# A change to a kernel

A Trainium2 kernel in Tile. Each change is traced through the code before it is run; then its result is given, and at the end why.

## The inputs

From the reference program:

~~~python
D_MODEL = 1024
BATCH = 1
SEQ = 1024
DEPTH = 4
GRID_W = 64
CTX_LEN = 256
N_MIXERS = 3
HEAD_DIM = 64
MIX_WIDTH = D_MODEL
A_HEADS = 16
A_KV_HEADS = 4
A_GROUP = A_HEADS // A_KV_HEADS
A_IN = A_HEADS * HEAD_DIM + 2 * A_KV_HEADS * HEAD_DIM + MIX_WIDTH
B_HEADS = MIX_WIDTH // HEAD_DIM
WIN_H = 8
WIN_W = 16
B_IN = 3 * B_HEADS * HEAD_DIM + MIX_WIDTH
C_HEADS = MIX_WIDTH // (2 * HEAD_DIM)
C_V_DIM = 2 * HEAD_DIM
C_IN = 2 * C_HEADS * 2 * HEAD_DIM + C_HEADS * C_V_DIM + MIX_WIDTH
N_A = (DEPTH + 2) // 3
N_B = (DEPTH + 1) // 3
N_C = DEPTH // 3
Q_BLOCK = 128
QB_ROWS = Q_BLOCK // GRID_W
ROPE_BASE = 10000.0
EPS = 1e-6
NEG_INF = -1e30
kernel_name = "hybrid_dit_interleaved_gqa_na_diff"
_drawn_inputs = setup_inputs
def setup_inputs(seed: int = 0) -> dict:
    key = jax.random.key(seed)
    ks = jax.random.split(key, 28)
    f32 = jnp.float32
    def nrm(k, shape, scale):
        return jax.random.normal(k, shape, f32) * scale
    def gain(k, shape):
        return 1.0 + 0.02 * jax.random.normal(k, shape, f32)
    d_in = D_MODEL ** -0.5
    d_mix = MIX_WIDTH ** -0.5
    return {
        "x": nrm(ks[0], (BATCH, SEQ, D_MODEL), 1.0),
        "c": nrm(ks[1], (BATCH, D_MODEL), 1.0),
        "ctx": nrm(ks[2], (BATCH, CTX_LEN, D_MODEL), 1.0),
        "c_ctx": nrm(ks[3], (D_MODEL,), 1.0),
        "norm_g": gain(ks[4], (DEPTH, D_MODEL)),
        "ada_w": nrm(ks[5], (DEPTH, D_MODEL, 3 * D_MODEL), 0.5 * d_in),
        "ada_b": nrm(ks[6], (DEPTH, 3 * D_MODEL), 0.01),
        "a_w_in": nrm(ks[7], (N_A, D_MODEL, A_IN), d_in),
        "a_q_g": gain(ks[8], (N_A, HEAD_DIM)),
        "a_k_g": gain(ks[9], (N_A, HEAD_DIM)),
        "a_w_out": nrm(ks[10], (N_A, MIX_WIDTH, D_MODEL), d_mix),
        "b_w_in": nrm(ks[11], (N_B, D_MODEL, B_IN), d_in),
        "b_q_g": gain(ks[12], (N_B, HEAD_DIM)),
        "b_k_g": gain(ks[13], (N_B, HEAD_DIM)),
        "b_rpb": nrm(ks[14], (N_B, B_HEADS, 2 * WIN_H - 1, 2 * WIN_W - 1), 0.1),
        "b_w_out": nrm(ks[15], (N_B, MIX_WIDTH, D_MODEL), d_mix),
        "c_w_in": nrm(ks[16], (N_C, D_MODEL, C_IN), d_in),
        "c_q_g": gain(ks[17], (N_C, HEAD_DIM)),
        "c_k_g": gain(ks[18], (N_C, HEAD_DIM)),
        "c_lam_q1": nrm(ks[19], (N_C, HEAD_DIM), 0.1),
        "c_lam_k1": nrm(ks[20], (N_C, HEAD_DIM), 0.1),
        "c_lam_q2": nrm(ks[21], (N_C, HEAD_DIM), 0.1),
        "c_lam_k2": nrm(ks[22], (N_C, HEAD_DIM), 0.1),
        "c_subln_g": gain(ks[23], (N_C, C_V_DIM)),
        "c_w_out": nrm(ks[24], (N_C, MIX_WIDTH, D_MODEL), d_mix),
    }
def setup_inputs(seed=0):
    import zlib
    import numpy as np
    out = dict(_drawn_inputs(seed))
    spreads = {}
    factors = {'norm_g': 8.0,
     'ada_b': 7.758,
     'a_q_g': 8.0,
     'a_k_g': 8.0,
     'b_q_g': 8.0,
     'b_k_g': 8.0,
     'b_rpb': 8.0,
     'c_q_g': 8.0,
     'c_k_g': 8.0,
     'c_lam_q1': 8.0,
     'c_lam_k1': 8.0,
     'c_lam_q2': 8.0,
     'c_lam_k2': 8.0,
     'c_subln_g': 8.0}
    for name, (base, spread) in spreads.items():
        noise = np.random.default_rng([zlib.crc32(name.encode()), seed]).standard_normal(out[name].shape)
        drawn = base * np.exp(spread * noise) if base else spread * noise
        out[name] = __import__('jax').numpy.asarray(drawn.astype(out[name].dtype))
    for name, factor in factors.items():
        out[name] = (out[name] * factor).astype(out[name].dtype)
    return out
~~~

## The kernel

This version passes the check below. Parts that the changes do not touch are left out, as marked.

~~~python
import math
from contextlib import ExitStack
import numpy as np
import concourse.bass as bass
import concourse.tile as tile
from concourse import mybir
from concourse.masks import make_identity
from concourse._compat import with_exitstack
F32 = mybir.dt.float32
F32R = mybir.dt.float32r
BF16 = mybir.dt.bfloat16
AF = mybir.ActivationFunctionType
ALU = mybir.AluOpType
AX = mybir.AxisListType
PSUM = bass.MemoryType.PSUM
DRAM = bass.MemoryType.DRAM
P = 128
D = 1024
KT = D // P
SEQ = 1024
CTX = 256
TOK = SEQ + CTX
HD = 64
GRID_W = 64
ROWS = SEQ // GRID_W
WIN_H, WIN_W = 8, 16
# ... lines 27 to 35 left out
def shape_constants():
    t = np.arange(SEQ).reshape(ROWS, GRID_W // BCOL, BCOL).transpose(1, 0, 2).ravel()
# ... lines 38 to 42 left out
    cr, sr, cc, sc = np.cos(ang_r), np.sin(ang_r), np.cos(ang_c), np.sin(ang_c)
    rope = np.stack([np.concatenate([cr, cr, cc, cc], 1), np.concatenate([sr, -sr, sc, -sc], 1)]).astype(np.float32)
    cs = np.clip(col - WIN_W // 2, 0, GRID_W - WIN_W)
    rs = np.clip(row - WIN_H // 2, 0, ROWS - WIN_H)
    nc_ = GRID_W - WIN_W + 1
    sel = np.zeros((NSEL, SEQ), np.float32)
    pen = np.full((NSEL, SEQ), -1e30, np.float32)
    for i in range(nc_):
        sel[i] = cs == i
# ... lines 52 to 60 left out
class Net:
    def __init__(self, ctx, tc, ins, out, depth):
        self.tc, self.nc, self.ins, self.out, self.depth = tc, tc.nc, ins, out, depth
        nc = self.nc
        self.sb = ctx.enter_context(tc.tile_pool(name="sb", bufs=1))
# ... lines 66 to 72 stand in the diff
        self.n += 1
        return f"{s}_{self.n}"
    def slot(self, shape, dt=F32, name="g"):
        w = int(np.prod(shape[1:]))
        assert w <= 1024
        if w <= 512:
            t = self.sb.tile([P, 512], dt, tag="h", name=self.uid(name), bufs=self.HALVES)
        else:
            t = self.sb.tile([P, 1024], dt, tag="g", name=self.uid(name), bufs=self.WHOLES)
        t = t[: shape[0], :w]
        if len(shape) == 3:
            t = t.rearrange("p (a b) -> p a b", b=shape[2])
        elif len(shape) == 4:
            t = t.rearrange("p (a b c) -> p a b c", b=shape[2], c=shape[3])
        return t
    def small(self, shape, tag, bufs, dt=F32):
        return self.sb.tile(shape, dt, tag=tag, name=self.uid(tag), bufs=bufs)
    def pa(self, name="pa"):
        return self.ps.tile([P, 1024], F32, tag="pa", name=self.uid(name), bufs=2)
    def pb(self, name="pb"):
        return self.ps.tile([P, 512], F32, tag="pb", name=self.uid(name), bufs=4)
    def dram(self, shape, dt=F32, name="d"):
        n = self.uid(name)
        return self.dr.tile(shape, dt, tag=n, name=n, bufs=1)
    def dma(self, out, in_):
        if out.dtype == F32R:
            out = out.bitcast(F32)
        if in_.dtype == F32R:
            in_ = in_.bitcast(F32)
        self.nc.sync.dma_start(out, in_)
    def round_act(self, out, in_, scale=1.0):
        self.nc.scalar.activation(out, in_, AF.Copy, scale=scale)
# ... lines 105 to 108 left out
    def rsqrt(self, ss, n, scale, extra=None):
# ... lines 110 to 120 left out
    def consts(self):
        nc, sb, ins = self.nc, self.sb, self.ins
        c = lambda shape, name, dt=F32: sb.tile(shape, dt, tag=name, name=name, bufs=1)
        self.ident = c([P, P], "ident")
        make_identity(nc, self.ident)
        self.ones = c([P, P], "ones")
# ... lines 127 to 144 left out
        rows = c([n + m, P], "cols")
# ... lines 146 to 157 left out
    def ada_product(self, acc, w, k, h):
        j = k % 4
        self.nc.tensor.matmul(
# ... lines 161 to 165 left out
            tile_position=(0, 32 * j),
        )
    def ada_columns(self, l, part, rows):
        nc = self.nc
        col = self.small([P, KT, 2], "col", 2)
        for h, pt in enumerate(self.transposed(rows)):
            nc.vector.tensor_reduce(
                out=col[:, h * 4 : h * 4 + 4],
                in_=pt.rearrange("p k (j s) -> p k s j", s=32)[:, :, 0:2, :],
                axis=AX.X,
# ... lines 176 to 196 left out
    def ada_steps(self, l, parts=(0, 1, 2)):
# ... lines 198 to 202 left out
        st = {}
# ... lines 204 to 206 left out
        def mult(part, h):
            acc = self.pb("ada")
# ... lines 209 to 215 left out
        def spread(part):
            if part < 2:
                self.ada_columns(l, part, st["rows"])
            else:
                self.ada_gates(l, st["rows"])
# ... lines 221 to 279 left out
    def weight_stream(self, w, c0):
# ... lines 281 to 284 left out
        def high(a):
            parts[a] = [self.slot([P, 2, 512], F32R, n) for n in ("whi", "wlo")]
            self.round_pool(parts[a][0], raw[a])
# ... lines 288 to 291 left out
    def weight_blocks(self, w, c0):
        f, loads, highs, lows = self.weight_stream(w, c0)
        return f, loads, [lambda a=a, b=b: (a(), b()) for a, b in zip(highs, lows)]
    def weight_steps(self, w, c0):
        f, loads, splits = self.weight_blocks(w, c0)
# ... lines 297 to 300 left out
        ps = self.pa("proj").rearrange("p (t c) -> p t c", c=512)
# ... lines 302 to 373 left out
        ps = self.pb("zT")[:, :n]
# ... lines 375 to 389 left out
    def z_steps(self, pair, groups):
        order = [(b, g) for b in range(4) for g in groups]
# ... lines 392 to 401 left out
    def run_blocks(self, w, blocks, early):
        last = {}
        pinned = lambda f: self.in_order(f, last, (self.nc.tensor.engine,))
        late = []
        clock = 0.0
        nxt = self.first_w
        for i, (c0, steps) in enumerate(blocks):
            wop = nxt
            loads, splits = [], []
            if i + 1 < len(blocks):
                nxt, loads, splits = self.weight_blocks(w, blocks[i + 1][0])
# ... lines 413 to 430 left out
        for _, g in late:
            pinned(g)
    class Heads:
        def __init__(self, net, name, n=8, swap=False):
            self.net = net
            self.t = net.dram([n, 2, HD, TOK], F32R, name)
            self.n, self.swap = n, swap
        def ap(self, i, part, t0, ap):
            part = 1 - part if self.swap else part
            return bass.AP(
                tensor=self.t.tensor, offset=self.t.offset + (i * 2 + part) * HD * TOK + t0, ap=ap
            )
        def write(self, src, part, nb, t0, n):
            for e in range(2):
                self.net.dma(
                    self.ap(e, part, t0, [[TOK, HD], [4 * HD * TOK, nb], [1, n]]), src[e * HD : (e + 1) * HD]
                )
        def one(self, i, part, t0, n, heads=1):
            return self.ap(i, part, t0, [[TOK, HD]] + [[2 * HD * TOK, heads]] * (heads > 1) + [[1, n]])
        def both(self, i, t0, n):
            return self.ap(i, 1 if self.swap else 0, t0, [[TOK, 2 * HD], [1, n]])
        def twice(self, dst, i, part, t0, n):
            for e in range(2):
                self.net.dma(dst[e * HD : (e + 1) * HD], self.one(i, part, t0, n))
    def load_k(self, scr, i, n):
        nc = self.nc
        kc = self.slot([P, 2, n, CTX], F32R, "kc")
# ... lines 458 to 460 left out
        nc.gpsimd.memset(kc[HD : HD + 1, 1].bitcast(F32), 1.0)
        out = []
        for h in range(n):
            k1 = self.slot([P, SEQ], F32R, "k1")
            k2 = self.slot([HD + 1, SEQ], F32R, "k2")
            self.dma(k1, scr.both(i + h, 0, SEQ))
            self.dma(k2[0:HD], scr.one(i + h, 0, 0, SEQ))
            nc.gpsimd.memset(k2[HD : HD + 1].bitcast(F32), 1.0)
            out.append(((k1, k2), kc[:, :, h, :]))
        return out
    @staticmethod
    def k_op(K, which, kt):
        lat, kc = K
        if kt < 8:
            return lat[which][:, kt * P : (kt + 1) * P]
        return kc[:, which, (kt - 8) * P : (kt - 7) * P]
    def load_q(self, scr, heads, t0, n):
        q1 = self.slot([P, 2, n], F32R, "q1")
        q2 = self.slot([HD + 1, 2, n], F32R, "q2")
        for hh, i in enumerate(heads):
            scr.twice(q1[:, hh, :], i, 0, t0, n)
        self.dma(q2[0:HD], scr.one(heads[0], 1, t0, n, heads=2))
        return q1, q2
    class Mixed:
        def __init__(self, net):
            self.net, self.t = net, {}
        def block(self, b, g):
            key = (b, g) if g < 2 else (b // 2, g)
            if key not in self.t:
                self.t[key] = self.net.slot([P, 2, 512] if g < 2 else [P, 4, CTX], name="og")
            return self.t[key] if g < 2 else self.t[key][:, (b % 2) * 2 : (b % 2) * 2 + 2, :]
        def get(self, pair, g):
            return self.block(pair // 2, g)[:, pair % 2, :]
    def inverse(self, s, n):
        nc = self.nc
        r = self.slot([P, n], name="r0")
        nc.scalar.activation(r, s, AF.Ln)
        nc.scalar.activation(r, r, AF.Exp, scale=-1.0)
        nc.gpsimd.tensor_tensor(s, s, r, op=ALU.mult)
        nc.vector.scalar_tensor_tensor(out=r, in0=s, scalar=-2.0, in1=r, op0=ALU.add, op1=ALU.mult)
        return r
    class Unit:
        pass
    def softmax_unit(self, qscr, heads, Ks, vsrc, og, pair, t0, n, kts, finish):
        nc = self.nc
        u = self.Unit()
        nq = n // P
        lat = [kt for kt in kts if kt < 8]
        st = {}
        def load():
            st["q"] = self.load_q(qscr, heads, t0, n)
# ... lines 512 to 534 stand in the diff
                out=st["mm"], in_=st["M"][:, : 2 * nq, : 3 if lat else 1], axis=AX.X, op=ALU.max
            )
        def rows():
            w = 2 * nq
            pt = self.pb("mT")
            nc.tensor.transpose(pt[:w, :P], st["mm"], self.ident)
            mr = self.small([32, P], "mr", 2, F32R)
            nc.scalar.activation(mr[:w], pt[:w, :P], AF.Copy, scale=-1.0)
            d = st["q"][1][HD : HD + 1].rearrange("o h q -> o (h q)")
            nc.scalar.dma_start(d.bitcast(F32), mr[:w].bitcast(F32))
        def scores(j, kt):
            q1, q2 = st["q"]
            if n == 512:
                ps = self.pa("st").rearrange("p (h q) -> p h q", h=2)
            else:
                ps = self.pb("st").rearrange("p (h q) -> p h q", h=2)
            for hh in range(2):
                K = st["K"][hh]
                nc.tensor.matmul(ps[:, hh, :], self.k_op(K, 0, kt), q1[:, hh, :], start=True, stop=False)
                nc.tensor.matmul(
                    ps[:, hh, :], self.k_op(K, 1, kt)[0 : HD + 1], q2[:, hh, :], start=False, stop=True
                )
            p = self.slot([P, 2, n], name="p")
# ... lines 558 to 588 stand in the diff
        def pv(j, kt):
            p, v = st["p", j], st["v"]
            if j == 0:
                st["o"] = self.pb("o")[:, :n]
            for hh in range(2):
                nc.tensor.matmul(
                    st["o"][hh * HD : (hh + 1) * HD, :],
                    v(hh, kt),
                    p[:, hh, :],
                    start=j == 0,
                    stop=j == N - 1,
                    tile_position=(0, hh * HD),
                )
            side = int(j > 0 and j >= N - 2)
            eng = nc.gpsimd if side == 0 else nc.vector
            if ("acc", side) not in st:
                st["acc", side] = p
# ... lines 606 to 620 stand in the diff
            starts.append(t)
            t += len(u.scores) // 2
        ev = []
        c, i = t, 0
        for u, g in reversed(list(zip(units, starts))):
            if c >= g - self.LEAD:
                c, i = g - self.LEAD - 1, len(self.SLOTS) - 1
            for m in reversed(u.maxima):
                ev.append((c + self.SLOTS[i], m))
                c, i = (c, i - 1) if i else (c - 1, len(self.SLOTS) - 1)
            ev.append((min(c, g - self.LEAD - 6) - 1.5, u.load))
            n = len(u.scores) // 2
            ev.append((g - self.LEAD - 1 + 0.3, u.whole))
            ev.append((g - self.LEAD + 0.17, u.rows))
# ... lines 635 to 649 stand in the diff
            ev.append((t - 7, load))
            ev.append((t - 2.95, prepare))
            for tl in tiles:
                for name, o in offsets.items():
                    f = getattr(tl, name, None)
                    if f is not None:
                        ev.append((t + o, f))
                t += 1
        for lo, hi, steps in extra:
            for i, x in enumerate(steps):
                ev.append((t * (lo + (hi - lo) * (i + 0.5) / len(steps)), x))
        last = {}
        return [(e, lambda f=f: self.in_order(f, last)) for e, f in sorted(ev, key=lambda e: e[0])]
    def queue(self, f):
        self.in_order(f, self.loads, (self.nc.sync.engine,))
    def in_order(self, f, last, engines=None):
# ... lines 666 to 670 left out
        for i in nc.cur_bb.bb.instructions[seen:]:
            if i.engine not in engines:
                continue
            if i.engine in last:
                self.tc.add_manual_dep(
# ... lines 676 to 678 left out
                    reason="order",
                )
            last[i.engine] = i.name
    def out_proj(self, l, wop, steps, og, tiles):
        nc = self.nc
        last = l == self.depth - 1
        gts, late = {}, []
        self.new_h()
        new = {t: self.block_rows(self.out, t) if last else self.dram([P, D], name="xres") for t in tiles}
        def load(h, t):
            s = 0 if t < 8 else 1
            cs = slice(h * 512, h * 512 + 512)
# ... lines 691 to 702 left out
        def split(t, blocks, ot):
            g, o = t // 4, (t % 4) * P
            for b in blocks:
                a = og.block(b, g)[:, :, o : o + P]
# ... lines 707 to 709 left out
        def products(ps, h, ot, ks):
            for k in ks:
                for j, (a, b) in enumerate(self.PROD):
# ... lines 713 to 715 left out
        def parts():
            return [self.slot([P, KT, P], F32R, "ogt") for _ in range(2)]
# ... lines 718 to 725 left out
        for i, (h, t) in enumerate(work):
            cs = slice(h * 512, h * 512 + 512)
            if i < len(steps):
                steps[i]()
            if i + 1 < len(work):
                start(i + 1)
            if i + 2 < len(work):
                ready.append(load(*work[i + 2]))
# ... lines 734 to 743 stand in the diff
            nc.vector.tensor_tensor(y, ps, gts[0 if t < 8 else 1][:, cs], op=ALU.mult)
            nc.gpsimd.tensor_tensor(x, x, y, op=ALU.add)
            self.dma(new[t][..., cs], x)
            if h == 0 or last:
                continue
            xn = self.slot([P, D], name="xn")
            self.norm_rows(xn, full)
            late.append((xn, t))
            if i == len(work) - 4:
                self.first_w, loads, splits = self.weight_blocks(*self.first_block(l + 1))
                for x in loads:
                    x()
        self.pending = [
            lambda xn=xn, tt=tt: self.modulate(self.transposed(xn), tt, self.mod[l + 1]) for xn, tt in late
# ... lines 758 to 766 left out
    def rope_tables(self, g):
# ... lines 768 to 771 left out
        for i in range(2):
            t = self.slot([P, 8, HD], name="rope")
            self.queue(lambda: self.dma(t, self.ins["rope"][i].rearrange("(t p) d -> p t d", p=P)))
            self.in_order(
                lambda: nc.gpsimd.tensor_tensor(t, t, gb.unsqueeze(1).to_broadcast([P, 8, HD]), op=ALU.mult),
                self.order,
            )
            tabs.append(t)
        return tabs, gb
    def layer_a(self, l, j, need_ctx, extra):
# ... lines 782 to 784 left out
        groups = range(3 if need_ctx else 2)
        og = self.og
        vt = []
        def vkeep(ps, tp):
            if tp % 2 == 0:
# ... lines 790 to 796 stand in the diff
        blocks = [(1024, self.pair_steps(qk))]
        for b in range(2):
            q = [(slice(0, 512), self.proj_qk(qscr[b], *qtab))]
            blocks.append((b * 512, self.pair_steps(q, 5 if need_ctx else 4)))
        for b in range(2):
            blocks.append((1536 + b * 512, self.z_steps(4 * b, groups)))
        cache = {}
        units = []
        def kget(g):
            if g not in cache:
                cache[g] = self.load_k(kscr, g, 1)
            return cache[g] * 2
        for g in range(4):
            def vsrc(g=g):
                return lambda hh, kt: vt[kt // 4][:, kt % 4, g * HD : (g + 1) * HD]
            todo = [(c * 512, 512, list(range(10)), pr) for c in range(2) for pr in range(2)]
            if need_ctx:
                todo += [(SEQ, CTX, [8, 9], pr) for pr in range(2)]
            for t0, n, kts, pr in todo:
                units.append(
                    self.softmax_unit(
                        qscr[g // 2], [g % 2 * 4 + 2 * pr + x for x in range(2)], lambda g=g: kget(g), vsrc, og,
                        2 * g + pr, t0, n, kts, self.finish_plain,
# ... lines 820 to 822 left out
        return og
# ... lines 824 to 838 left out
        self.dma(dst, bass.AP(tensor=tab.tensor, offset=tab.offset + h * RLEN + o, ap=[[32, 16], [1, 8], [1, TSPAN]]))
    MROW = HD + NSEL
    def window_tiles(self, i):
# ... lines 842 to 844 left out
        self.win[i] = [[self.slot([P, SEQ], F32R, n) for n in ("q2", "k2")] for _ in range(2)]
        for m, n in enumerate(("sel", "pen")):
            raw = self.slot([P, SEQ], name="raw")
# ... lines 848 to 853 left out
    def head_b(self, q, k, i0, tab, h0, vsrc, og, pair, need_ctx):
        nc = self.nc
        R, SC = self.MROW, HD**-0.5
        st = {}
        def load():
            win = self.window_tiles(pair % 2)
            for hh in range(2):
                q1 = self.slot([P, SEQ], F32R, "q1")
                k1 = self.slot([P, SEQ], F32R, "k1")
                q2, k2 = win[hh]
                self.dma(k1, k.both(i0 + hh, 0, SEQ))
                self.dma(q1, q.both(i0 + hh, 0, SEQ))
                self.dma(k2[0:HD], k.one(i0 + hh, 0, 0, SEQ))
                self.dma(q2[0:HD], q.one(i0 + hh, 0, 0, SEQ))
                st[hh] = (q1, q2, k1, k2)
            c = self.slot([P, 4, CTX], F32R, "kc")
# ... lines 870 to 875 stand in the diff
                self.load_bias(T[:, hh, :], tab, h0 + hh)
            st["raw"] = T
            if need_ctx:
                qc = self.slot([P, 2, CTX], F32R, "qc")
                for h in range(2):
                    self.dma(qc[:, h, :], q.both(i0 + h, SEQ, CTX))
                st["qc"] = qc
            st["v"] = vsrc()
        def prepare():
            T = st["raw"]
            st["T"] = self.slot([P, 2, 3 * P], name="biasb")
            for hh in range(2):
                nc.gpsimd.tensor_scalar(
# ... lines 889 to 892 left out
                    scalar1=1.0, scalar2=0.0, op0=ALU.mult, op1=ALU.add,
                )
        def value(o, ops):
            for m, (b, p) in enumerate(ops):
                for hh in range(2):
                    nc.tensor.matmul(
# ... lines 899 to 906 stand in the diff
            nb, n = len(blocks), len(blocks) * P
            g, i = j // 4, j % 4
            qs = slice(j * P, (j + 1) * P)
            d = {}
            def scores():
                c = st["c"]
                pc = self.pb("sc").rearrange("p (h k) -> p h k", h=2)
# ... lines 914 to 920 stand in the diff
                c0 = (blocks[0] - j + 1) * P
                ps = self.pa("st").rearrange("p (h k) -> p h k", h=2)[:, :, :n]
                for hh in range(2):
                    q1, q2, k1, k2 = st[hh]
                    nc.tensor.matmul(ps[:, hh, :], q1[:, qs], k1[:, ks], start=True, stop=False)
                    nc.tensor.matmul(ps[:, hh, :], q2[0:R, qs], k2[0:R, ks], start=False, stop=True)
                x = self.slot([P, 2, 3 * P], name="p")[:, :, :n]
                ml = self.small([P, 2], "ml", 4)
                for hh in range(2):
                    nc.vector.tensor_tensor_reduce(
                        out=x[:, hh, :], in0=ps[:, hh, :], in1=st["T"][:, hh, c0 : c0 + n], scale=1.0,
                        scalar=-3e38, op0=ALU.add, op1=ALU.max, accum_out=ml[:, hh : hh + 1],
# ... lines 933 to 935 left out
                d["x"], d["m"], d["pc"] = x, m, pc
            def exps():
                m, pc, x = d["m"], d["pc"], d["x"]
                both = self.slot([P, 2, 2, CTX], name="pc")
                d["xc"], d["tc"] = both[:, 0], both[:, 1]
                s = d["s"] = self.small([P, 2, 2], "sm", 4)
                for a, b, e in ((d["xc"], pc, 0), (x, x, 1)):
                    for hh in range(2):
                        nc.scalar.activation(
                            a[:, hh, :], b[:, hh, :], AF.Exp, scale=SC, bias=m[:, hh : hh + 1],
                            accum_out=s[:, hh, e : e + 1],
                        )
            def sums():
                s = d["s"]
# ... lines 950 to 958 stand in the diff
                    for m in range(2):
                        s = slice(m * P, (m + 1) * P)
                        nc.tensor.transpose(turned[:, hh, s], d["xc"][:, hh, s], self.ident)
                nc.scalar.activation(d["tc"], turned, AF.Copy)
                d["tl"] = self.slot([P, 2, 3 * P], name="ptl")[:, :, :n]
                turned = self.pa("pT").rearrange("p (h k) -> p h k", h=2)
                for hh in range(2):
                    for m in range(nb):
                        s = slice(m * P, (m + 1) * P)
                        nc.tensor.transpose(turned[:, hh, s], d["x"][:, hh, s], self.ident)
                nc.vector.tensor_copy(d["tl"], turned[:, :, :n])
            def products():
# ... lines 971 to 979 stand in the diff
            t = self.Tile()
            d = {}
            def scores():
                c, qc = st["c"], st["qc"]
                pc = d["pc"] = self.pa("sc").rearrange("p (a k) -> p a k", k=CTX)
                for hh in range(2):
                    for i in range(2):
# ... lines 987 to 993 stand in the diff
            def exps():
                x = d["x"] = self.slot([P, 4, CTX], name="p")
                s = d["s"] = self.small([P, 4], "sc", 2)
                for a in range(4):
                    nc.scalar.activation(
                        x[:, a, :], d["pc"][:, a, :], AF.Exp, scale=SC, bias=d["m"][:, a : a + 1],
                        accum_out=s[:, a : a + 1],
# ... lines 1001 to 1008 stand in the diff
                    for m in range(2):
                        for i in range(2):
                            nc.tensor.transpose(
                                turned[:, hh, m, i * P : (i + 1) * P],
                                d["x"][:, hh * 2 + i, m * P : (m + 1) * P],
                                self.ident,
                            )
                d["t"] = self.slot([P, 2, 2, CTX], name="pt")
                nc.scalar.activation(d["t"], turned, AF.Copy)
# ... lines 1018 to 1024 stand in the diff
    def layer_b(self, l, j, need_ctx, extra):
        ins, nc = self.ins, self.nc
        w = ins["b_w_in"][j]
        groups, pairs = range(3 if need_ctx else 2), 5 if need_ctx else 4
        gains = []
        for g in (ins["b_q_g"][j : j + 1], ins["b_k_g"][j : j + 1]):
            gc = self.small([P, 1], "gcol", 2)
            self.queue(lambda: self.dma(gc, bass.AP(tensor=g.tensor, offset=g.offset, ap=[[0, 2], [1, HD], [1, 1]])))
            gains.append(gc)
        kscr = [self.Heads(self, "k", swap=True) for _ in range(2)]
        qscr = [self.Heads(self, "q") for _ in range(2)]
        vscr = [self.dram([TOK, 512], name="v") for _ in range(2)]
        whole = lambda f, n: self.pair_steps([(slice(0, 512), f)], n)
        blocks = []
        for b in range(2):
            blocks.append((1024 + b * 512, whole(self.proj_qk(kscr[b], None, gains[1]), 5)))
            blocks.append((b * 512, whole(self.proj_qk(qscr[b], None, gains[0]), pairs)))
            blocks.append((2048 + b * 512, whole(self.proj_rows(vscr[b]), 5)))
        for b in range(2):
            blocks.append((3072 + b * 512, self.z_steps(4 * b, groups)))
        tab = []
        self.in_order(lambda: self.queue(lambda: tab.append(self.bias_table(ins["b_rpb"][j]))), self.order)
        tab = tab[0]
        og = self.og
        self.win = {}
        cache = {}
        def vget(b):
            if b not in cache:
                cache[b] = []
                for t0, n in GROUPS:
                    s = self.slot([P, n, 256], name="vl")
                    cs = slice(b % 2 * 256, b % 2 * 256 + 256)
                    self.dma(s, vscr[b // 2][t0 * P : (t0 + n) * P, cs].rearrange("(t p) c -> p t c", p=P))
                    cache[b].append(s)
            return cache[b]
        heads = []
        for b in range(4):
            for pr in range(2):
                def vsrc(b=b, pr=pr):
                    vt = vget(b)
                    return lambda hh, kt: vt[kt // 4][:, kt % 4, (2 * pr + hh) * HD : (2 * pr + hh + 1) * HD]
                heads.append(
                    self.head_b(
                        qscr[b // 2], kscr[b // 2], b % 2 * 4 + 2 * pr, tab, 4 * b + 2 * pr, vsrc, og,
# ... lines 1069 to 1075 stand in the diff
        nc, ins = self.nc, self.ins
        v = self.slot([P, 4, HD], name="lam")
        for i, n in enumerate(("c_lam_q1", "c_lam_k1", "c_lam_q2", "c_lam_k2")):
            a = ins[n]
            ap = bass.AP(tensor=a.tensor, offset=a.offset + j * HD, ap=[[0, P], [1, HD]])
            self.queue(lambda: self.dma(v[:, i, :], ap))
        prod = self.slot([P, 2, HD], name="lamp")
        nc.vector.tensor_tensor(prod, v[:, 0::2, :], v[:, 1::2, :], op=ALU.mult)
        s = self.small([P, 2], "lams", 1)
        nc.vector.tensor_reduce(out=s, in_=prod, axis=AX.X, op=ALU.add)
        nc.scalar.activation(s, s, AF.Exp)
        lam = self.small([P, 1], "lam", 1)
        nc.vector.scalar_tensor_tensor(
            out=lam, in0=s[:, 0:1], scalar=init, in1=s[:, 1:2], op0=ALU.add, op1=ALU.subtract
# ... lines 1090 to 1092 left out
    def head_c(self, q, k, i0, vsrc, gain, og, pair, need_ctx):
        nc = self.nc
        SC = HD**-0.5
        st = {}
# ... lines 1097 to 1111 stand in the diff
                    self.dma(qc[:, h, :], q.both(i0 + h, SEQ, CTX))
            for m in range(2):
                st["ctx", m] = (qc[:, m, :] if need_ctx else None, c[:, m, :], c[:, 2 + m, :])
            st["v"] = vsrc()
        def prepare():
            pass
        def group(g, nq):
            st["s", g] = self.small([P, 4, 2], "cs", 6)
            st["ss", g] = self.small([P, 16], "ss", 6)[:, :nq]
            st["o", g] = self.slot([P, 4, P], name="ol")[:, :nq]
# ... lines 1122 to 1128 stand in the diff
            nc.vector.scalar_tensor_tensor(
                out=r, in0=r, scalar=self.lam, in1=S[:, :, 0], op0=ALU.mult, op1=ALU.mult
            )
            return r
        def combine(a, b, r):
            nc.gpsimd.tensor_scalar(out=b, in0=b, scalar1=r, scalar2=0.0, op0=ALU.mult, op1=ALU.add)
            nc.gpsimd.tensor_tensor(a, a, b, op=ALU.add)
        def value(g, i, ops):
            o = self.pb("o")[:, :P]
            for m, (p, kt) in enumerate(ops):
                nc.tensor.matmul(o, p, st["v"](kt), start=m == 0, stop=m == len(ops) - 1)
# ... lines 1140 to 1143 left out
        def gate(g, nq):
            st["rstd", g] = self.rsqrt(st["ss", g], nq, 1.0 / P, extra=st["s", g][:, :nq, 0])
        def scale(g, nq):
            oo = st["o", g]
            for i in range(nq):
                nc.scalar.activation(oo[:, i, :], oo[:, i, :], AF.Copy, scale=st["rstd", g][:, i : i + 1])
        def finish(g, nq):
            n = nq * P
            pt = self.pb("oT")[:, :n]
            for i in range(nq):
                nc.tensor.transpose(pt[:, i * P : (i + 1) * P], st["o", g][:, i, :], self.ident)
            a = og.get(pair, g)
            nc.vector.scalar_tensor_tensor(out=a, in0=pt, scalar=gain, in1=a, op0=ALU.mult, op1=ALU.mult)
        def last(t, g, nq):
            t.gate, t.scale, t.finish = lambda: gate(g, nq), lambda: scale(g, nq), lambda: finish(g, nq)
        def tile(j):
# ... lines 1160 to 1162 left out
            def near():
                if i == 0:
                    group(g, 4)
                pc = d["pc"] = self.pb("sc").rearrange("p (m k) -> p m k", m=2)
# ... lines 1167 to 1171 left out
            def scores(m):
                mx = d["mx"]
                ps = d["ps", m] = self.pa("st")
                for c in range(2):
                    sl = slice(c * 512, c * 512 + 512)
# ... lines 1177 to 1182 left out
            def exps(m):
                mx, pc = d["mx"], d["pc"]
# ... lines 1185 to 1196 left out
            def sums():
                s, xc = d["s"], d["xc"]
                x0, x1 = d["x", 0], d["x", 1]
                S = st["s", g][:, i : i + 1, :]
                nc.vector.tensor_tensor(S[:, 0], s[:, :, 0], s[:, :, 1], op=ALU.add)
                r = ratio(S)
                nc.vector.scalar_tensor_tensor(
                    out=x0[:, :512], in0=x1[:, :512], scalar=r, in1=x0[:, :512], op0=ALU.mult, op1=ALU.add
                )
                combine(xc[:, 0, :], xc[:, 1, :], r)
                combine(x0[:, 512:], x1[:, 512:], r)
            def turn(h):
# ... lines 1209 to 1211 left out
                for b in range(4):
                    sl = slice((h * 4 + b) * P, (h * 4 + b + 1) * P)
# ... lines 1214 to 1219 left out
            def turn_near():
                pt = self.pb("pT")
                for b in range(2):
                    sl = slice(b * P, (b + 1) * P)
                    nc.tensor.transpose(pt[:, sl], d["xc"][:, 0, sl], self.ident)
                nc.scalar.activation(d["tc"], pt[:, :CTX], AF.Copy)
            def products():
# ... lines 1227 to 1235 left out
        def ctx_tiles():
            t = self.Tile()
            d = {}
            def scores():
                group(2, 2)
                pc = d["pc"] = self.pa("sc").rearrange("p (a k) -> p a k", k=CTX)
# ... lines 1242 to 1247 left out
            def exps():
# ... lines 1249 to 1254 left out
            def sums():
                r = ratio(st["s", 2][:, :2, :])
                for i in range(2):
                    combine(d["x"][:, 2 * i, :], d["x"][:, 2 * i + 1, :], r[:, i : i + 1])
            def turn():
# ... lines 1260 to 1265 left out
            def products():
# ... lines 1267 to 1272 left out
    def layer_c(self, l, j, need_ctx, extra):
# ... lines 1274 to 1281 left out
        kscr = [self.Heads(self, "k", swap=True) for _ in range(2)]
# ... lines 1283 to 1286 left out
        whole = lambda f, n: self.pair_steps([(slice(0, 512), f)], n)
# ... lines 1288 to 1293 left out
        og = self.og
        vc, heads = {}, []
        def vget(b):
            if b not in vc:
                vc[b] = []
                for t0, n in GROUPS:
                    s = self.slot([P, n, 256], name="vl")
                    cs = slice(b % 2 * 256, b % 2 * 256 + 256)
# ... lines 1302 to 1314 left out
        offsets = dict(
# ... lines 1316 to 1320 left out
    def run(self):
        ins, depth, nc = self.ins, self.depth, self.nc
        self.mod, self.gate = {}, {}
# ... lines 1324 to 1337 left out
        self.first_w, loads, splits = self.weight_blocks(*self.first_block(0))
# ... lines 1339 to 1342 left out
        acc = [self.pa("ada") for _ in range(2)]
        rows = [self.slot([P, D], name="adar") for _ in range(2)]
        def products():
# ... lines 1346 to 1358 left out
        def turn(t):
# ... lines 1360 to 1371 left out
        for l in range(depth):
# ... lines 1373 to 1378 left out
            left, loads, highs, lows = self.weight_stream(w, 0)
# ... lines 1380 to 1383 left out
            og = layer(l, j, not last, extra)
# ... lines 1385 to 1410 left out
~~~

## The check

Each version is built for the chip and then run in the instruction-level simulator with its race detector on. The run must end, and the outputs must be finite and agree with the reference within bounds. A version can fail by a data race, a semaphore race, a deadlock, NaN or inf, wrong values, a read of memory that it has not written, or a refusal by the build. The simulator fills memory that was never written with NaN and refuses most reads of bytes that still belong to an earlier tile. Tile gives a tile its slot at its first write; tiles of one tag take their slots in the order in which the code first writes them, while other ready work may be reordered; a deadlock over slots is found when the kernel is built. The race detector takes semaphore waits and drains, with what follows from them, as order. Queue order serves between TensorE's matmuls and transposes, except in the row-tile case below; on another engine it does not order a compute instruction's write after an earlier compute instruction's read, whatever the distance. It also counts as data races, when nothing orders them, two engines on one PSUM bank and 32-partition quadrant, reads included; two matmuls from different row tiles of one tiling mode into one bank and quadrant; and two Pool instructions in which different Q7 cores both read or both write the same 16 partitions, the cores being counted from each operand's start partition. A wait on an engine's compute instruction covers its earlier compute instructions. Most reads of SBUF or PSUM bytes last written under another tensor's name are refused, padding included.

## Change 1, to the kernel above

~~~diff
--- before.py
+++ after.py
@@ -66,7 +66,7 @@
         self.ps = ctx.enter_context(tc.tile_pool(name="ps", bufs=1, space=PSUM))
         self.dr = ctx.enter_context(tc.tile_pool(name="dr", bufs=1, space=DRAM))
         self.n = 0
-        self.loads, self.order, self.pending = {}, {}, []
+        self.loads, self.order, self.pending, self.tail = {}, {}, [], []
         self.consts()
     WHOLES, HALVES = 42, 12
     def uid(self, s):
@@ -512,23 +512,35 @@
             st["K"] = Ks()
             st["M"] = self.small([P, 8, 3], "M", 3)
             st["v"] = vsrc()
-        def max_lat(hh, qt, c):
-            q1 = st["q"][0]
-            k1 = st["K"][hh][0][0]
-            ps = self.pb("sl")
-            nc.tensor.matmul(
-                ps, q1[:, hh, qt * P : (qt + 1) * P], k1[:, c * 512 : c * 512 + 512], start=True, stop=True
-            )
-            nc.vector.tensor_reduce(out=st["M"][:, hh * nq + qt, c : c + 1], in_=ps, axis=AX.X, op=ALU.max)
-        def max_ctx(hh, a):
-            q1 = st["q"][0]
-            ps = self.pb("sc").rearrange("p (q k) -> p q k", k=CTX)
-            kc = st["K"][hh][1]
+        def high(hh, kt):
+            rows = slice(hh * HD, hh * HD + HD)
+            K = st["K"][hh][kt][1 - hh] if kt == 0 else st["K"][hh][1][:, 1 - hh, :]
+            return K[rows], st["q"][0][rows, hh, :]
+        def max_lat(qt, c):
+            for hh in range(2):
+                k, q = high(hh, 0)
+                ps = self.pb("sl")
+                nc.tensor.matmul(
+                    ps, q[:, qt * P : (qt + 1) * P], k[:, c * 512 : c * 512 + 512], start=True, stop=True,
+                    tile_position=(hh * HD, 0),
+                )
+                st["ps", hh] = ps
+            for hh in range(2):
+                o = st["M"][:, hh * nq + qt, c : c + 1]
+                nc.vector.tensor_reduce(out=o, in_=st["ps", hh], axis=AX.X, op=ALU.max)
+        def max_ctx(a):
+            ps = [self.pb("sc").rearrange("p (q k) -> p q k", k=CTX) for _ in range(2)]
             for i in range(2):
                 qt = a * 2 + i
-                nc.tensor.matmul(ps[:, i, :], q1[:, hh, qt * P : (qt + 1) * P], kc[:, 0, :], start=True, stop=True)
-            o = st["M"][:, hh * nq + a * 2 : hh * nq + a * 2 + 2, 2 if lat else 0]
-            nc.vector.tensor_reduce(out=o, in_=ps, axis=AX.X, op=ALU.max)
+                for hh in range(2):
+                    k, q = high(hh, 1)
+                    nc.tensor.matmul(
+                        ps[hh][:, i, :], q[:, qt * P : (qt + 1) * P], k, start=True, stop=True,
+                        tile_position=(hh * HD, 0),
+                    )
+            for hh in range(2):
+                o = st["M"][:, hh * nq + a * 2 : hh * nq + a * 2 + 2, 2 if lat else 0]
+                nc.vector.tensor_reduce(out=o, in_=ps[hh], axis=AX.X, op=ALU.max)
         def whole():
             st["mm"] = self.small([P, 32], "mm", 3)[:, : 2 * nq]
             nc.vector.tensor_reduce(
@@ -558,31 +570,11 @@
             nc.scalar.activation(p, ps, AF.Exp, scale=HD**-0.5)
             st["p", j] = p
         u.load, u.whole, u.rows = load, whole, rows
-        u.maxima = [
-            lambda h=h, q=q, c=c: max_lat(h, q, c) for h in range(2) for q in range(nq) for c in range(2) if lat
-        ]
-        u.maxima += [lambda h=h, a=a: max_ctx(h, a) for h in range(2) for a in range(nq // 2)]
+        u.maxima = [lambda q=q, c=c: max_lat(q, c) for q in range(nq) for c in range(2) if lat]
+        u.maxima += [lambda a=a: max_ctx(a) for a in range(nq // 2)]
         u.scores = [lambda j=j, kt=kt: scores(j, kt) for j, kt in enumerate(kts)]
-        u.products, u.sums, u.end = finish(st, kts, n, pair, t0, og)
+        u.products, u.ends = finish(st, kts, n, pair, t0, og)
         return u
-    def finish_chunk(self, o, acc, n, t0, og, pair):
-        nc = self.nc
-        sp = self.pb("sum")[:, :n]
-        for hh in range(2):
-            nc.tensor.matmul(
-                sp[hh * HD : (hh + 1) * HD, :],
-                self.ones[:, :HD],
-                acc[:, hh, :],
-                start=True,
-                stop=True,
-                tile_position=(0, hh * HD),
-            )
-        s = self.slot([P, n], name="s")
-        nc.scalar.activation(s, sp, AF.Copy)
-        og = og.get(pair, t0 // 512)
-        nc.vector.tensor_tensor(og, o, og, op=ALU.mult)
-        r = self.inverse(s, n)
-        nc.vector.scalar_tensor_tensor(out=og, in0=og, scalar=-1.0, in1=r, op0=ALU.mult, op1=ALU.mult)
     def finish_plain(self, st, kts, n, pair, t0, og):
         nc = self.nc
         N = len(kts)
@@ -606,15 +598,37 @@
             else:
                 a = st["acc", side]
                 eng.tensor_tensor(a, a, p, op=ALU.add)
-        def sums():
+        gate = og.get(pair, t0 // 512)
+        def mixed():
+            nc.vector.tensor_tensor(gate, st["o"], gate, op=ALU.mult)
             a = st["acc", 0]
-            if ("acc", 1) in st:
-                nc.vector.tensor_tensor(a, a, st["acc", 1], op=ALU.add)
-        def end():
-            self.finish_chunk(st["o"], st["acc", 0], n, t0, og, pair)
-        return [lambda j=j, kt=kt: pv(j, kt) for j, kt in enumerate(kts)], sums, end
+            nc.vector.tensor_tensor(a, a, st["acc", 1], op=ALU.add)
+        def spread():
+            sp = st["s"] = self.pb("sum")[:, :n]
+            for hh in range(2):
+                nc.tensor.matmul(
+                    sp[hh * HD : (hh + 1) * HD, :],
+                    self.ones[:, :HD],
+                    st["acc", 0][:, hh, :],
+                    start=True,
+                    stop=True,
+                    tile_position=(0, hh * HD),
+                )
+            r = st["r"] = self.slot([P, n], name="r")
+            nc.scalar.activation(r, sp, AF.Ln)
+            nc.scalar.activation(r, r, AF.Exp, scale=-1.0)
+        def error():
+            st["e"] = self.slot([P, n], name="e")
+            nc.vector.tensor_tensor(st["e"], st["s"], st["r"], op=ALU.mult)
+        def step():
+            nc.scalar.activation(st["e"], st["e"], AF.Copy, scale=-1.0, bias=2.0)
+        def over():
+            nc.gpsimd.tensor_tensor(st["r"], st["r"], st["e"], op=ALU.mult)
+            nc.gpsimd.tensor_tensor(gate, gate, st["r"], op=ALU.mult)
+        ends = [(0.47, mixed), (1.5, spread), (2.1, error), (2.2, step), (2.5, over)]
+        return [lambda j=j, kt=kt: pv(j, kt) for j, kt in enumerate(kts)], ends
     LEAD = 2
-    SLOTS = (0.0, 0.1, 0.2, 0.25)
+    SLOTS = (0.25, 0.8)
     def unit_events(self, units, extra=()):
         starts, t = [], 0
         for u in units:
@@ -635,15 +649,16 @@
             for j, (a, b) in enumerate(zip(u.scores, u.products)):
                 ev.append((g + j // 2 + (0.15 if j % 2 else 0.05), a))
                 ev.append((g + j // 2 + 1 + (0.45 if j % 2 else 0.4), b))
-            ev.append((g + n + 0.5, u.sums))
-            ev.append((g + n + 1 + 0.35, u.end))
+            ev += [(g + n + o, f) for o, f in u.ends]
         for lo, hi, steps in extra:
             for i, x in enumerate(steps):
                 e = t * (lo + (hi - lo) * (i + 0.5) / len(steps))
                 ev.append((math.floor(e) + 0.6 + (e % 1) / 10, x))
         last = {}
         pinned = lambda f: self.in_order(f, last, (self.nc.tensor.engine,))
-        return [(e, lambda f=f: pinned(f)) for e, f in sorted(ev, key=lambda e: e[0])]
+        ev = [(e, lambda f=f: pinned(f)) for e, f in sorted(ev, key=lambda e: e[0])]
+        self.tail = [f for e, f in ev if e >= t + 1.3]
+        return [(e, f) for e, f in ev if e < t + 1.3]
     def tile_events(self, heads, offsets, extra=()):
         ev, t = [], 0
         for load, prepare, tiles in heads:
@@ -734,10 +749,12 @@
             full, x = ready.pop(0)
             ps = self.pb("y")
             products(ps, h, halves.pop(i), range(KT))
+            while self.tail:
+                self.tail.pop(0)()
             if i + 1 == len(work) and not last:
                 for step in splits:
                     step()
-            if late:
+            if len(late) > 1:
                 xn, tt = late.pop(0)
                 self.modulate(self.transposed(xn), tt, self.mod[l + 1])
             y = self.slot([P, 512], name="yg")
@@ -790,7 +807,7 @@
                 vt.append(self.slot([P, 4 if tp < 4 else 2, 256], name="v"))
             o = tp % 2 * 2
             self.nc.scalar.activation(vt[tp // 2][:, o : o + 2, :], ps, AF.Copy)
-        kscr = self.Heads(self, "k", 4)
+        kscr = self.Heads(self, "k", 4, swap=True)
         qscr = [self.Heads(self, "q") for _ in range(2)]
         qk = [(slice(0, 256), self.proj_qk(kscr, *self.rope_tables(kg))), (slice(256, 512), vkeep)]
         qtab = self.rope_tables(qg)
@@ -870,6 +887,7 @@
             for h in range(2):
                 self.dma(c[:, h, :], k.both(i0 + h, SEQ, CTX))
             self.dma(c[0:HD, 2:4, :], k.one(i0, 0, SEQ, CTX, heads=2))
+            nc.gpsimd.memset(c[HD : HD + 1, 2:4, :].bitcast(F32), 0.0)
             st["c"] = c
             T = self.slot([P, 2, TSPAN], name="bias")
             for hh in range(2):
@@ -899,8 +917,23 @@
                         o[hh * HD : (hh + 1) * HD, :], st["v"](hh, b), p[:, hh, :],
                         start=m == 0, stop=m == len(ops) - 1, tile_position=(0, hh * HD),
                     )
-        def normalise(a, r):
-            nc.gpsimd.tensor_scalar(out=a, in0=a, scalar1=r, scalar2=0.0, op0=ALU.mult, op1=ALU.add)
+        def diagonals(r, m):
+            a = self.slot([P, m, P], name="diag")
+            for i in range(m):
+                nc.gpsimd.tensor_scalar(
+                    out=a[:, i, :], in0=self.ident, scalar1=r[:, i : i + 1], scalar2=0.0, op0=ALU.mult, op1=ALU.add
+                )
+            return a
+        def gate(o, a, diag):
+            n = a.shape[1]
+            rb = self.pb("rb")[:, :n]
+            for hh in range(2):
+                nc.tensor.matmul(
+                    rb[hh * HD : (hh + 1) * HD, :], self.ones[:, :HD], diag[:, hh, :],
+                    start=True, stop=True, tile_position=(0, hh * HD),
+                )
+            nc.vector.tensor_tensor(a, rb, a, op=ALU.mult)
+            nc.vector.tensor_tensor(a, o, a, op=ALU.mult)
         def tile(j):
             t = self.Tile()
             blocks = list(range(max(j - 1, 0), min(j + 2, 8)))
@@ -914,7 +947,9 @@
                 for hh in range(2):
                     q1, q2 = st[hh][:2]
                     nc.tensor.matmul(pc[:, hh, :], q1[:, qs], c[:, hh, :], start=True, stop=False)
-                    nc.tensor.matmul(pc[:, hh, :], q2[0:HD, qs], c[0:HD, 2 + hh, :], start=False, stop=True)
+                    nc.tensor.matmul(
+                        pc[:, hh, :], q2[0 : HD + 1, qs], c[0 : HD + 1, 2 + hh, :], start=False, stop=True
+                    )
                 m = self.small([P, 2], "mx", 4)
                 nc.vector.tensor_reduce(out=m, in_=pc, axis=AX.X, op=ALU.max)
                 ks = slice(blocks[0] * P, blocks[0] * P + n)
@@ -950,9 +985,7 @@
                 r = self.small([P, 2], "rs", 4)
                 nc.vector.tensor_tensor(r, s[:, :, 0], s[:, :, 1], op=ALU.add)
                 nc.vector.reciprocal(r, r)
-                for a in (d["xc"], d["x"]):
-                    for hh in range(2):
-                        normalise(a[:, hh, :], r[:, hh : hh + 1])
+                d["r"] = diagonals(r, 2)
             def turn():
                 turned = self.pb("pT").rearrange("p (h k) -> p h k", h=2)
                 for hh in range(2):
@@ -971,9 +1004,7 @@
                 o = self.pb("o")[:, :P]
                 cut = lambda a, m: a[:, :, m * P : (m + 1) * P]
                 value(o, [(8 + m, cut(d["tc"], m)) for m in range(2)] + [(b, cut(d["tl"], m)) for m, b in enumerate(blocks)])
-                cs = slice(i * P, (i + 1) * P)
-                a = og.get(pair, g)[:, cs]
-                nc.vector.tensor_tensor(a, o, a, op=ALU.mult)
+                gate(o, og.get(pair, g)[:, i * P : (i + 1) * P], d["r"])
             t.scores, t.exps, t.sums, t.turn, t.products = scores, exps, sums, turn, products
             return t
         def ctx_tiles():
@@ -987,7 +1018,7 @@
                         q_ = qc[:, hh, i * P : (i + 1) * P]
                         o = pc[:, hh * 2 + i, :]
                         nc.tensor.matmul(o, q_, c[:, hh, :], start=True, stop=False)
-                        nc.tensor.matmul(o, q_[0:HD], c[0:HD, 2 + hh, :], start=False, stop=True)
+                        nc.tensor.matmul(o, q_[0 : HD + 1], c[0 : HD + 1, 2 + hh, :], start=False, stop=True)
                 m = d["m"] = self.small([P, 4], "mc", 2)
                 nc.vector.tensor_reduce(out=m, in_=pc, axis=AX.X, op=ALU.max)
                 nc.vector.tensor_scalar_mul(m, m, -SC)
@@ -1001,8 +1032,7 @@
                     )
             def sums():
                 nc.vector.reciprocal(d["s"], d["s"])
-                for a in range(4):
-                    normalise(d["x"][:, a, :], d["s"][:, a : a + 1])
+                d["r"] = diagonals(d["s"], 4).rearrange("p (h i) q -> p h (i q)", h=2)
             def turn():
                 turned = self.pa("pT").rearrange("p (h m q) -> p h m q", h=2, m=2)
                 for hh in range(2):
@@ -1018,7 +1048,7 @@
             def products():
                 o = self.pb("o")[:, :CTX]
                 value(o, [(8 + m, d["t"][:, :, m, :]) for m in range(2)])
-                nc.vector.tensor_tensor(og.get(pair, 2), o, og.get(pair, 2), op=ALU.mult)
+                gate(o, og.get(pair, 2), d["r"])
             t.scores, t.exps, t.sums, t.turn, t.products = scores, exps, sums, turn, products
             return t
         return load, prepare, [tile(j) for j in range(8)] + ([ctx_tiles()] if need_ctx else [])
@@ -1069,7 +1099,7 @@
                         2 * b + pr, need_ctx,
                     )
                 )
-        offsets = dict(scores=0, exps=0.85, sums=1.5, turn=2.7, products=3.3)
+        offsets = dict(scores=0, exps=0.85, sums=1.9, turn=2.45, products=3.2)
         self.project_attend(w, blocks, self.tile_events(heads, offsets, extra), 0)
         return og
     def lambdas(self, j, init):
@@ -1097,15 +1127,17 @@
         def load():
             for m in range(2):
                 k1, q1 = (self.slot([P, SEQ], F32R, n) for n in ("k1", "q1"))
-                k2 = self.slot([HD, SEQ], F32R, "k2")
+                k2 = self.slot([HD + 1, SEQ], F32R, "k2")
                 self.dma(k1, k.both(i0 + m, 0, SEQ))
-                self.dma(k2, k.one(i0 + m, 0, 0, SEQ))
+                self.dma(k2[0:HD], k.one(i0 + m, 0, 0, SEQ))
+                nc.gpsimd.memset(k2[HD : HD + 1].bitcast(F32), 0.0)
                 self.dma(q1, q.both(i0 + m, 0, SEQ))
                 st["lat", m] = (q1, k1, k2)
             c = self.slot([P, 4, CTX], F32R, "kc")
             for h in range(2):
                 self.dma(c[:, h, :], k.both(i0 + h, SEQ, CTX))
             self.dma(c[0:HD, 2:4, :], k.one(i0, 0, SEQ, CTX, heads=2))
+            nc.gpsimd.memset(c[HD : HD + 1, 2:4, :].bitcast(F32), 0.0)
             if need_ctx:
                 qc = self.slot([P, 2, CTX], F32R, "qc")
                 for h in range(2):
@@ -1122,7 +1154,7 @@
         def product(ps, q_, key, m, sl):
             k1, k2 = st[key, m][1:]
             nc.tensor.matmul(ps, q_, k1[:, sl], start=True, stop=False)
-            nc.tensor.matmul(ps, q_[0:HD], k2[0:HD, sl], start=False, stop=True)
+            nc.tensor.matmul(ps, q_[0 : HD + 1], k2[0 : HD + 1, sl], start=False, stop=True)
         def ratio(S):
             r = self.small([P, 2], "rs", 4)[:, : S.shape[1]]
             nc.vector.reciprocal(r, S[:, :, 1])
~~~

### Trace

1. Hunks in order.
- `__init__`: new list `self.tail`.
- `high`, `max_lat`, `max_ctx`: the maxima become K=64 matmuls on row tiles 0 and 64, two "pb" tiles per call.
- `u.maxima` shrinks; `finish_chunk` is removed; `finish` returns `ends`.
- `mixed`, `spread`, `error`, `step`, `over` replace `sums`/`end`; new "h" slots r, e; "sum" lives longer; `SLOTS` has two entries.
- `unit_events`: events at or after t+1.3 go to `self.tail`.
- `out_proj`: the tail runs after the first `products`; `len(late) > 1`.
- `layer_a`: `kscr` gets `swap=True`.
- `head_b`: memset of `c[64, 2:4]`; K=65 matmuls; `diagonals` and `gate` ("rb" in "pb", "diag" in "h"); new offsets.
- `head_c`: `k2` has 65 rows, memsets, K=65 matmuls.

2. Operands of `high`. `load_q` fills `q1[:, hh]` with part 0 twice. With swap, logical part 0 is stored in physical 1. `both(i)` calls `ap(i, 1, ...)`, which maps to physical 0, so `k1` = [logical 1; logical 0]. `k2[0:HD]` = `one(i, 0)` = logical 0.
- Latent, hh=0: `st["K"][0][0][1]` = `k2`, rows 0:64, logical 0, against `q1[0:64]`.
- Latent, hh=1: `k1[64:128]`, logical 0, against `q1[64:128]`. Both operands start at partition 64, equal to `tile_position=(64, 0)`.
- Context: `kc[:, 1]` rows 0:64 and `kc[:, 0]` rows 64:128. The loads of `kc` are left out (lines 458 to 460).
The maximum is now q0·k0 rather than q0·(k0+k1). It only shifts the exponent and cancels in the ratio. With gains of 8, raw scores reach some thousands; a low part of relative size 1e-3 moves the exponent by under a few units after the 1/8 scale. No overflow. In `scores`, q1·k1 sums both parts in either order, and `k2` is logical 0 with or without swap.

3. Row tiles and banks. The Trainium skill, PSUM — Partial Sum Buffer, states that different row tiles may not write one bank together. In `max_lat` each hh takes its own `self.pb("sl")`; in `max_ctx` `ps[0]` and `ps[1]` are separate tiles, and both are live until their reduces. Slot reuse waits on the previous tile's reader. In `max_ctx` the second `start=True` clears bits only; nothing accumulates. Closed by `ps = [self.pb("sc")... for _ in range(2)]`.

4. The "pb" count (4 slots) in layer A. A latent unit has 10 kts, n=5 ticks, 8+2=10 maxima at two per tick: for the unit at g, c runs from g-3 down to g-7, at .25 and .8. For a unit ending at E=g+5: "o" is first written at g+1.4, last by pv(9) at E+0.45, and read by `mixed` at E+0.47. The next "o" starts at E+1.4. "sum" is written at E+1.5 and last read by `error` at E+2.1. At the maxima call at E+1.8 the live tiles are next "o", "sum", and two "sl": 4 of 4. At E+2.25 "sum" is released by `error`, written earlier in code.
Context units (one tick, starts G and G+1): scores in "pb" at G+0.05, G+0.15, released by their Exp; oA G+1.4 to G+1.47; previous "sum" G+1.5 to G+2.1; oB G+2.4 to G+2.47; sumA G+2.5 to G+3.1; next latent "o" from G+3.4; sumB G+3.5 to G+4.1. At G+3.8: "o", sumB, two maxima, again 4. An `extra` step with `self.pb("ada")` falls at .6 to .7; its body is left out, so its lifetime is unknown.

5. `mixed` reads `st["acc", 1]` without the old guard. N=10: j=8 gives side 1. N=2: j=0 side 0, j=1 side `int(1>0 and 1>=0)`=1. The key always exists. pv(N-1) sits at g+n+0.45, before 0.47.

6. Arithmetic of the ends. r=exp(-ln s); e=s·r; e=2-e; r=r·e; gate=o·gate·r. The old form was og·(-1)·((s·r-2)·r), the same value. `error` has one PSUM input; `over` on GpSimd touches SBUF only, all operands from partition 0. The ScalarE read (Ln) and the VectorE read of "sum" are ordered through r. `step` uses Copy with the constant `bias=2.0`; the Trainium skill, ScalarE: Activation LUTs, gives scale and bias as immediates for an ACTIVATE. Whether the builder takes it for Copy is not shown.

7. The tail. The cut is t+1.3. For the last unit g+n=t: `mixed` (t+0.47) stays, and `spread` (t+1.5), `error`, `step`, `over` go to the tail. With `need_ctx` the unit before ends at t-1: `error` t+1.1 and `step` t+1.2 stay, `over` at t+1.5 goes to the tail.
So until the tail runs, two gates lack the factor r. With `need_ctx` these are pairs 6 and 7 of the context group (g=2). Without it the last `todo` entry is c=1, pr=1: pair 7, t0=512, g=1; the unit before ends at t-5, its `over` at t-2.5.
Who reads og before the tail? `split(t, ...)` reads `og.block(b, t // 4)`. The tail runs in trip i=0, after `start(1)` and the first `products`. Splits traced before then belong to the opening work items. The order of `work` and the body of `start` are left out (lines 718 to 725). The printed `s = 0 if t < 8`, `g = t // 4` show that only tiles 8, 9 (or 4 to 7 in the last layer) read the stale gates; tiles 0 and 1 have g=0. The printed lines show no stale read. "y" plus "sum" plus the transposes fit in "pb": "sum" is released by `error` within the tail. For layers B and C the tail is already empty.

8. `len(late) > 1`. One more "xn" stays in "g"; the remainder goes to `self.pending`, built as `for xn, tt in late`, so none is dropped. The "g" total of 42 cannot be summed from the printed lines.

9. K=65 in layer B. `q2[0:65]` row 64 is the first mask row of the window tile; `q2[0:R]` with R=HD+NSEL is read two matmuls later, and `sel[i] = cs == i` is finite. Were q2's row the -1e30 penalty, times 0 it is still 0. `c[64, 2:4]` is written by the new memset under the same tile; `q_[0:65]` lies in a 128-row load from `both`. The added term is zero. The memset starts at partition 64, one partition, as a float32 view. Layer C is the same: `k2[64]` and `c[64, 2:4]` are zeroed, `q1` and `qc` are full loads, `"ctx"` keys use `c[:, 2+m, :]`.

10. `diagonals` and `gate`. diag[q, hh, j] = ident·r[q, hh]; ones[:, :64]ᵀ·diag gives rb[d, j] = r[j, hh] on partitions hh·64 onward, matching o's layout [d, query]. Context: index a = hh·2+i, rearranged to (h, (i q)), 256 columns, as in `turned`. Width 4·128=512 fits "h". Both `tensor_tensor` calls have one PSUM input. Unnormalised p is at most 1. "pb" in layer B: "sc" lives 0 to 0.85, "pT" briefly at .45, "o" and "rb" at .2 with the current "sc": 3 of 4. "xc" and "x" are now read at `turn` without a GpSimd pass, ordered on the Exp. "diag" lives 1.9 to 3.2, two at most, in 12 "h" slots whose total is not formed here.

11. Weighing. No printed line yields a certain fault. The open risks in order: slot counts at exactly 4 of 4 "pb" beside the unseen ada step (build deadlock), the Copy bias, and the tail against the unseen order of `work`. The riskiest new access is the pair of row-tiled matmuls, closed by the separate `self.pb` tile per hh. The forecast is a pass.

Verdict before the run: it passes the check (chance of passing: 62 in 100).

### Result

The version read memory that it had not written, or went out of bounds.

~~~text
RuntimeError: Attempt to read data for sbuf tensor M_373_2286 (id: 298) accessed memory that's partially uninitialized
~~~

## Trying a fix

The message reports a partly unwritten SBUF tensor, `M_373_2286`. Its name is that of `self.small([P, 8, 3], "M", 3)` in `softmax_unit`, which `whole` reduces. The maxima are placed backwards from `c, i = g - self.LEAD - 1, len(self.SLOTS) - 1`. With `LEAD = 2` and `SLOTS = (0.25, 0.8)` the last one of a unit lands at g-3+0.8 = g-2.2, but `whole` is at g-3+0.3 = g-2.7. So `whole` is traced first and reads the last `max_ctx` entries of column 2 before they are written. The old last slot, 0.25, lay below 0.3; the new `SLOTS` line set the fault off. The repair must put `whole` after g-2.2 and before `rows` at g-1.83. Moving `whole` keeps the new spacing of the maxima, which moving the slots would not.

~~~diff
--- before.py
+++ after.py
@@ -645,5 +645,5 @@
             ev.append((min(c, g - self.LEAD - 6) - 1.5, u.load))
             n = len(u.scores) // 2
-            ev.append((g - self.LEAD - 1 + 0.3, u.whole))
+            ev.append((g - self.LEAD - 1 + 0.85, u.whole))
             ev.append((g - self.LEAD + 0.17, u.rows))
             for j, (a, b) in enumerate(zip(u.scores, u.products)):
~~~

`whole` moves to g-2.15, behind every maximum of its unit and ahead of the transpose in `rows`. It uses no PSUM. Around context units three "M" tiles can be live, the two context ones and the next latent one, which fits 3 slots; a fourth is first written later. The placement of the matmuls is unchanged. What remains is a second fault behind this one, chiefly the tail beside the left-out order of `work`. A pass is more likely than not. Chance of passing: 85 in 100.

The patched version passed the check.

The run confirms that `whole` was traced too early; the patched version was not run on a chip. The patch cures the fault, leaving less room between `whole` and `rows`. A last `SLOTS` value below 0.3 would also mend it, at the cost of the new spacing. "the last one of a unit lands at g-3+0.8" fails for context units followed by a latent unit: theirs lie at g-5.75 and g-6.2.

## Why change 1 failed

The deciding rule comes from the code: events are traced in the order of `sorted(ev, key=lambda e: e[0])`, and a reader must come there after the writes of the bytes that it reads. Before the change the last maximum of a latent unit stood at g-2.75, just ahead of `whole`, and that protected these lines.

By the code a chip would be harmed too (not run): a large positive stale value in the row maximum would drive every exponential of its query to zero ahead of `AF.Ln`.

The trace in hindsight. Step 4 held the deciding numbers: "c runs from g-3 down to g-7, at .25 and .8". It used them only to count "pb" slots. No step visited the unchanged line `ev.append((g - self.LEAD - 1 + 0.3, u.whole))`, printed in the same loop. Step 1 recorded only that "`SLOTS` has two entries", and the trace assumed that all maxima still precede `whole`.

Step 11's "No printed line yields a certain fault" is therefore false: the fault follows from printed constants on every schedule. The trace's three open risks (4 of 4 "pb" slots, `bias=2.0` on Copy, the tail against `work`) sit in lines that the patched version keeps, and they passed the check there.

To carry over. When a change alters the time offsets of events that are sorted into trace order, compute each moved writer's new time against the time of every reader of the bytes it writes, and each moved reader's against its writers. For moved writers, the largest new offset is the one to test first.
